# A change to a kernel

A Trainium2 kernel in Tile. Each change is traced through the code before it is run; then its result is given, and at the end why.

## The inputs

From the reference program:

~~~python
D_MODEL = 1024
BATCH = 1
SEQ = 512
DEPTH = 1
N_META = 16
EPS = 1e-6
DA_HEADS = 4
DA_HEAD_DIM = 64
DA_V_DIM = 2 * DA_HEAD_DIM
DA_WIDTH = DA_HEADS * DA_V_DIM
ROPE_THETA = 500000.0
ROPE_DIM = DA_HEAD_DIM // 4
Q_BLOCK = 128
GLA_HEADS = 4
GLA_DK = 64
GLA_DV = 128
GLA_WIDTH = GLA_HEADS * GLA_DV
GLA_GATE_RANK = 16
GLA_TAU = 16.0
GLA_CHUNK = 64
MIX_WIDTH = DA_WIDTH + GLA_WIDTH
IN_SIZES = (DA_HEADS * 2 * DA_HEAD_DIM, DA_HEADS * 2 * DA_HEAD_DIM, DA_WIDTH, GLA_HEADS * GLA_DK, GLA_HEADS * GLA_DK, GLA_WIDTH, GLA_WIDTH, GLA_GATE_RANK, GLA_GATE_RANK)
IN_WIDTH = sum(IN_SIZES)
PEER_HEADS = 8
PEER_NKEYS = 128
PEER_EXPERTS = PEER_NKEYS * PEER_NKEYS
PEER_KEY_DIM = 128
PEER_TOPK = 16
PEER_BLOCK = 256
GRID_W = 64
CTX_LEN = 256
D_FOURIER = 256
FOURIER_GROUPS = 4
D_CONV = 256
CONV_WIDTH = 31
N_NA_HEADS = 8
NA_HEAD_DIM = 64
D_NA = N_NA_HEADS * NA_HEAD_DIM
WIN_ROWS = 8
WIN_COLS = 16
QKV_START = D_FOURIER + 2 * D_CONV
KV_START = QKV_START + D_NA
N_MOD = 6
def setup_inputs(seed=0):
    out = dict(first_inputs(seed))
    for name, value in second_inputs(seed + 1).items():
        if name != "x":
            out[name + "_2"] = value
    return out
def setup_inputs(seed=0):
    import zlib
    import numpy as np
    out = dict(_drawn_inputs(seed))
    spreads = {}
    factors = {'da_subln_w': 3.25,
     'gla_gate_b_f': 2.976,
     'gla_gate_b_b': 3.168,
     'gla_norm_w': 3.85,
     'final_norm_w': 2.989,
     'norm1_g_2': 3.514,
     'conv_dw_b_2': 24.358,
     'conv_norm_g_2': 18.743,
     'conv_norm_b_2': 43.986,
     'conv_pw_b_2': 39.244,
     'na_rpb_2': 8.0,
     'norm2_g_2': 3.369,
     'ln2_w': 2.859}
    for name, (base, spread) in spreads.items():
        noise = np.random.default_rng([zlib.crc32(name.encode()), seed]).standard_normal(out[name].shape)
        drawn = base * np.exp(spread * noise) if base else spread * noise
        out[name] = jnp.asarray(drawn.astype(out[name].dtype))
    for name, factor in factors.items():
        out[name] = (out[name] * factor).astype(out[name].dtype)
    return out
~~~

## The kernel

This version passes the check below. Parts that the changes do not touch are left out, as marked.

~~~python
from contextlib import ExitStack
import numpy as np
import concourse.bass as bass
import concourse.tile as tile
from concourse import mybir
F32 = mybir.dt.float32
F32R = mybir.dt.float32r
BF16 = mybir.dt.bfloat16
I32 = mybir.dt.int32
U32 = mybir.dt.uint32
AF = mybir.ActivationFunctionType
OP = mybir.AluOpType
AX = mybir.AxisListType
PSUM = bass.MemoryType.PSUM
DRAM = bass.MemoryType.DRAM
D = 1024
KT = 8
N = 512
META = 16
T = N + META
EPS = 1e-6
LN_EPS = 1e-5
# ... lines 23 to 27 left out
COFF = {}
_o = 0
for _n, _w in COLS:
    COFF[_n] = (_o, _w)
    _o += _w
NCOL = _o
# ... lines 34 to 48 left out
    dq, dk, dv, gq, gk, gv, gr, zf, zb = np.split(w, np.cumsum([512, 512, 512, 256, 256, 512, 512, 16])[:8], axis=1)
    qk = np.concatenate([np.concatenate([gq[:, h * 64:h * 64 + 64], gk[:, h * 64:h * 64 + 64]], 1) for h in range(4)], 1)
    o['w1t'] = _ktile(np.concatenate([dq, dk, qk, gr], 1), 128)
    o['w1z'] = _ktile(np.concatenate([zf, zb], 1), 32)[0]
    o['w1v'] = np.concatenate([_ktile(dv, 512), _ktile(gv, 512)], 0).reshape(2, 128, 4, 1024).transpose(0, 2, 1, 3).copy()
    g2 = np.zeros((128, 4, 128), np.float32)
# ... lines 55 to 60 left out
    def col(v):
        return v.reshape(-1, 128).T
    gb = np.concatenate([i['gla_gate_b_f'][0].reshape(4, 64).T, i['gla_gate_b_b'][0].reshape(4, 64).T], 0)
    cols = dict(ln1=col(i['ln1_w'][0]), subln=col(i['da_subln_w'][0]), glanorm=col(i['gla_norm_w'][0]), gateb=gb,
                ln2=col(i['ln2_w'][0]), fin1=col(i['final_norm_w']), n1g=col(i['norm1_g_2'][0]),
                n2g=col(i['norm2_g_2'][0]), fin2=col(i['final_norm_g_2']), adab=col(i['ada_b_2'][0]),
                dwb=col(i['conv_dw_b_2'][0]), cng=col(i['conv_norm_g_2'][0]), cnb=col(i['conv_norm_b_2'][0]),
                pwb=col(i['conv_pw_b_2'][0]),
                dw=np.concatenate([i['conv_dw_w_2'][0][:, :128].T, i['conv_dw_w_2'][0][:, 128:].T], 1),
# ... lines 70 to 95 left out
    hf = np.zeros((128, 3), np.float32)
# ... lines 97 to 149 left out
def program(tc, a, dbg=None):
    dbg = dbg or {}
    nc = tc.nc
    V, S, PE, G = nc.vector, nc.scalar, nc.tensor, nc.gpsimd
    top = ExitStack()
    const = top.enter_context(tc.tile_pool(name="const", bufs=1))
    def dump(name, ap):
        if name in dbg:
            nc.sync.dma_start(dbg[name], ap)
    ident = const.tile([128, 128], F32, name="ident")
    nc.sync.dma_start(ident, a['ident'])
    cols = const.tile([128, NCOL], F32, name="cols")
    nc.sync.dma_start(cols, a['cols'])
    ones = const.tile([128, 128], F32, name="ones")
    V.memset(ones, 1.0)
    half = const.tile([128, 3], F32, name="half")
    nc.sync.dma_start(half, a['half'])
    biases = {}
    def cconst(v):
        if v not in biases:
            t = const.tile([128, 1], F32, name=f"c{len(biases)}")
            V.memset(t, v)
            biases[v] = t
        return biases[v]
    def col(name, k=0):
        o = COFF[name][0] + k
        return cols[:, o:o + 1]
    def mm3(out, lhs, rhs, first, last):
        PE.matmul(out, lhs[0], rhs[0], start=first, stop=False)
        PE.matmul(out, lhs[0], rhs[1], start=False, stop=False)
        PE.matmul(out, lhs[1], rhs[0], start=False, stop=last)
# ... lines 181 to 185 left out
    def split(hi, lo, raw):
        S.copy(hi, raw)
        V.tensor_sub(lo, raw, hi.bitcast(F32))
    def wsplit(pool, src, n=1024, bufs=4, tag="w", rbufs=3):
        raw = pool.tile([128, n], F32, name=tag + "raw", bufs=rbufs)
        nc.sync.dma_start(raw, src)
        hi = pool.tile([128, n], F32R, name=tag + "hi", bufs=bufs)
        lo = pool.tile([128, n], F32R, name=tag + "lo", bufs=bufs)
        split(hi, lo, raw)
        return hi, lo
    def rstd_of(pool, ps, n, feat, eps, tag="rs", bufs=1):
        y = pool.tile([128, n], F32, name=tag + "y", bufs=bufs)
        b = pool.tile([128, n], F32, name=tag + "b", bufs=bufs)
        S.activation(y, ps, AF.Ln, bias=cconst(eps), scale=1.0 / feat)
        S.activation(y, y, AF.Exp, scale=-0.5)
        V.tensor_mul(b, y, y)
        V.scalar_tensor_tensor(b, ps, eps * feat, b, op0=OP.add, op1=OP.mult)
        V.tensor_scalar(b, b, -0.5 / feat, 1.5, op0=OP.mult, op1=OP.add)
# ... lines 204 to 217 stand in the diff
    W2 = ap1.tile([128, 4, N], F32, name="W2")
    km = ap1.tile([128, 4, META], F32, name="km")
# ... lines 220 to 258 stand in the diff
                for k in range(KT):
                    w_ = (wh[:, k * 128:k * 128 + 128], wl[:, k * 128:k * 128 + 128])
                    for hf in range(2):
                        sl = slice(hf * 264, hf * 264 + 264)
                        mm3(p[:, hf, :264], w_, (xh[:, k, sl], xl[:, k, sl]), k == 0, k == KT - 1)
            else:
                p = psB()
# ... lines 266 to 275 stand in the diff
                S.activation(w1v[:, 0:264], p[:, 0, :264], AF.Copy, scale=half[:, 2:3])
                S.activation(w1v[:, 264:512], p[:, 1, :248], AF.Copy, scale=half[:, 2:3])
                w2v = W2[:, h]
                V.tensor_copy(w2v[0:64, 0:264], p[64:128, 0, :264])
                V.tensor_copy(w2v[0:64, 264:512], p[64:128, 1, :248])
                V.tensor_copy(km[0:64, h], p[64:128, 1, 248:264])
# ... lines 282 to 287 stand in the diff
            for k in range(KT):
                w_ = (wh[:, k * 32:k * 32 + 32], wl[:, k * 32:k * 32 + 32])
# ... lines 290 to 426 stand in the diff
            for h in range(2):
                p = psB()
                for b in range(4):
# ... lines 430 to 449 stand in the diff
                        for b in range(4):
                            sl = slice(b * 128, b * 128 + 128)
                            PE.matmul(p[:, sl], XK[:, h, sl], X[:, h, sl], start=True, stop=True)
                        p4 = p.rearrange("p (a b) -> p a b", a=4)
# ... lines 454 to 460 left out
                    elif s == 128:
                        p = psB()
                        for j in range(4):
                            i = j ^ 1
                            PE.matmul(p[:, j * 128:j * 128 + 128], XK[:, h, j * 128:j * 128 + 128],
                                      X[:, h, i * 128:i * 128 + 128], start=True, stop=True)
                        for j in range(4):
# ... lines 468 to 487 stand in the diff
            V.tensor_copy(sm[0:64, :, 0:META - 1], LG[0:64, hs, N + 1:T])
            d = 1
            while d < META:
                s2 = gp.tile([128, 2, META], F32, name="sm2", bufs=2)
                V.tensor_copy(s2, sm)
                V.tensor_add(sm[:, :, 0:META - d], s2[:, :, 0:META - d], s2[:, :, d:META])
                d *= 2
            S.activation(sm, sm, AF.Exp, scale=1.0 / 16)
            V.tensor_mul(sm, sm, km[:, hs])
            X = gp.tile([128, 2, N], F32, name="X", bufs=2)
# ... lines 498 to 519 stand in the diff
        PE.matmul(pn, ones, sq, start=k == 0, stop=k == KT - 1)
    hp_ = top.enter_context(tc.tile_pool(name="h", bufs=1, side="right"))
    h1 = hp_.tile([128, KT, N], F32, name="h1")
    hnp = ExitStack()
    hpool = hnp.enter_context(tc.tile_pool(name="hn", bufs=1, side="right"))
# ... lines 525 to 533 stand in the diff
            p = psB()
            for k in range(KT):
# ... lines 536 to 542 stand in the diff
            split(hn[0][:, k], hn[1][:, k], xp[:, k])
        for g in range(2):
            p = psB()
# ... lines 546 to 559 stand in the diff
    gnat = up.tile([128, 128], F32, name="gnat")
    iota = rp.tile([128, 128], F32, name="iota")
    nc.sync.dma_start(iota, a['iota'])
    ts = rp.tile([128, 4, 16, 16], F32, name="ts")
    ti = rp.tile([128, 4, 16, 16], U32, name="ti")
    with ExitStack() as es:
        wp = es.enter_context(tc.tile_pool(name="wq", bufs=1))
        skey = wp.tile([128, 16, 128], F32, name="skey")
        nc.sync.dma_start(skey, a['skey'])
        for j in range(16):
            wh, wl = wsplit(wp, a['peerq'][j], bufs=2)
# ... lines 571 to 591 left out
    def route(nt):
# ... lines 593 to 596 left out
        t1 = ts[:, nt, 1:16:2]
# ... lines 598 to 620 left out
        V.tensor_tensor(ab[1], bits[2], bits[3], op=OP.subtract)
        V.scalar_tensor_tensor(ab[1], bp2, 64.0, ab[1], op0=OP.is_lt, op1=OP.mult)
        V.tensor_tensor(ab[1], ab[1], bits[3], op=OP.add)
# ... lines 624 to 635 left out
        V.tensor_tensor(g, bs, bs[:, :, 0:1].to_broadcast([128, 8, 16]), op=OP.subtract)
        S.activation(g, g, AF.Exp)
        z = rp.tile([128, 8], F32, name="gz")
        V.reduce_sum(z, g, AX.X)
# ... lines 640 to 645 stand in the diff
        for j, t in enumerate((i1, i2, g)):
            PE.transpose(p[:, j * 128:j * 128 + 128], t, ident)
        trt = rp.tile([128, 3, 128], F32, name="trt", bufs=2)
        S.copy(trt, p[:, :384].rearrange("p (a b) -> p a b", a=3))
        neg = rp.tile([128, 2, 128], F32, name="neg", bufs=2)
        S.mul(neg, trt[:, 0:3:2], -1.0)
        for n0 in range(0, 128, 64):
            gs = rp.tile([128, 128, 64], F32, name="gs", bufs=2)
            for n1 in range(0, 64, 8):
                oa = rp.tile([128, 8, 128], F32, name="oa", bufs=2)
                ob = rp.tile([128, 8, 128], F32, name="ob", bufs=3)
                m = n0 + n1
                V.tensor_tensor(oa, iota[:, None, :].to_broadcast([128, 8, 128]),
# ... lines 659 to 665 stand in the diff
                        V.tensor_scalar(ob[:, q], iota, trt[:, 0, n:n + 1], trt[:, 2, n:n + 1], op0=OP.is_equal,
                                        op1=OP.mult)
                for q0 in range(0, 8, 4):
                    p = psR.tile([128, 512], F32, name="pg", bufs=4)
# ... lines 670 to 672 left out
            for q in range(0, 128, 32):
                nc.sync.dma_start(gd[q:q + 32, :, nt * 128 + n0:nt * 128 + n0 + 64].rearrange("a b n -> b a n"),
                                  gs[:, q:q + 32])
    for nt in range(3):
        spread(nt)
    i1, i2, g = route(3)
# ... lines 679 to 685 stand in the diff
    def prep_u(i):
        if i < 128:
            us[i] = wsplit(up, a['ut'][i], bufs=2, tag="u")
    def upass(i):
        wh, wl = us.pop(i)
# ... lines 691 to 706 left out
    vp = pe.enter_context(tc.tile_pool(name="vp", bufs=1))
    po = [[psO.tile([128, 512], F32, name=f"po{n}{d}") for d in range(2)] for n in range(3)]
    def prep_v(i):
# ... lines 710 to 713 left out
        wh, wl = wsplit(vp, a['v'][i * 128:i * 128 + 128], bufs=2, tag="v")
# ... lines 715 to 724 left out
    def vpass(i):
        wh, wl, ch, cl = vs.pop(i)
# ... lines 727 to 735 left out
        r = vp.tile([128, D], F32, name="gr", bufs=3)
        G.indirect_dma_start(r, None, src, bass.IndirectOffsetOnAxis(ap=idx[:, j:j + 1], axis=0))
        return r
    def gather_u(j):
        r = gath(a['u'], j)
        V.tensor_tensor_reduce(out=junk, in0=r, in1=hnat, scale=1.0, scalar=0.0, op0=OP.mult, op1=OP.add,
                               accum_out=aact[:, j:j + 1])
# ... lines 743 to 749 left out
    def gathers():
# ... lines 751 to 755 left out
        for j in range(128):
            gather_v(j)
            yield
    with tc.manual_schedule(engines={nc.vector.engine}):
# ... lines 760 to 772 stand in the diff
            if i >= NG - 1 and i < 127:
                upass(i + 1)
                prep_v(i + 1)
            vpass(i)
        for _ in gth:
            pass
    V.tensor_add(acc[0], acc[0], acc[1])
    for n in range(4):
        if n < 3:
            o = vp.tile([128, D], F32, name="gr", bufs=3)
# ... lines 783 to 786 left out
        for g in range(2):
            p = psU.tile([128, 512], F32, name="pu")
            for k in range(4):
                kk = 4 * g + k
# ... lines 791 to 795 left out
    dump('h2', h1)
    b2 = ExitStack()
    psx = ExitStack()
    ps = psx.enter_context(tc.tile_pool(name="ps2", bufs=1, space=PSUM))
# ... lines 800 to 826 stand in the diff
    V.tensor_add(mod, mod, cols[:, ab:ab + 48])
    V.tensor_add(modc, modc, cols[:, ab:ab + 16])
    scl = cp.tile([128, 3, KT], F32, name="scl")
    for j, (m, g) in enumerate(((mod[:, 8:16], 'n1g'), (modc[:, 8:16], 'n1g'), (mod[:, 32:40], 'n2g'))):
        o = COFF[g][0]
        V.scalar_tensor_tensor(scl[:, j], m, 1.0, cols[:, o:o + 8], op0=OP.add, op1=OP.mult)
    def modulated(pool, src, n, sc_, sh, hi, lo):
        pn = psB()
        for k in range(KT):
            norm_sum(pool, src[:, k], k, pn[:, :n])
        rs = rstd_of(pool, pn[:, :n], n, D, EPS)
# ... lines 838 to 842 left out
    with ExitStack() as es:
        fp = es.enter_context(tc.tile_pool(name="fin1", bufs=1))
        pn = psB()
        for k in range(KT):
            norm_sum(fp, h1[:, k], k, pn)
        rs = rstd_of(fp, pn, N, D, EPS)
# ... lines 849 to 852 left out
    np_ = nst.enter_context(tc.tile_pool(name="na", bufs=1))
    qz = np_.tile([128, 8, N], F32, name="qz")
# ... lines 855 to 865 left out
    with ExitStack() as es:
        lp = es.enter_context(tc.tile_pool(name="lat", bufs=1, side="right"))
        wp = es.enter_context(tc.tile_pool(name="w2", bufs=1, side="right"))
# ... lines 869 to 877 left out
        for j in (4, 5, 6, 7, 8, 9, 10, 11, 2, 3, 0, 1):
# ... lines 879 to 882 left out
            if j < 2:
                pv = p.rearrange("p (c r) -> p r c", r=8)
# ... lines 885 to 898 left out
        ws = [wsplit(wp, a['w2v'][c]) for c in range(4)]
# ... lines 900 to 915 left out
        ws = [wsplit(wp, a['w2u'][c]) for c in range(2)]
# ... lines 917 to 926 left out
    mixp = mp.enter_context(tc.tile_pool(name="mix2", bufs=1, side="right"))
    mix = [mixp.tile([128, KT, N], F32R, name=f"mx{j}") for j in range(2)]
    pc_ = "p (r c) -> p c r"
    with ExitStack() as es:
        vp = es.enter_context(tc.tile_pool(name="conv", bufs=1, side="right"))
# ... lines 932 to 949 left out
        rs = rstd_of(vp, p, N, 256, LN_EPS, tag="cr")
# ... lines 951 to 962 left out
        fp = es.enter_context(tc.tile_pool(name="fou", bufs=1, side="right"))
# ... lines 964 to 988 left out
        ap_ = es.enter_context(tc.tile_pool(name="natt", bufs=1, side="right"))
# ... lines 990 to 993 left out
            bias = ap_.tile([128, 256], F32, name="bias", bufs=4)
# ... lines 995 to 1030 left out
        with tc.tile_pool(name="dbgp", bufs=1) as dbp:
# ... lines 1032 to 1036 left out
        wp = es.enter_context(tc.tile_pool(name="wo2", bufs=1, side="right"))
# ... lines 1038 to 1046 left out
    with ExitStack() as es:
        lp = es.enter_context(tc.tile_pool(name="ml", bufs=1, side="right"))
        with ExitStack() as e2:
            hp2 = e2.enter_context(tc.tile_pool(name="ml1", bufs=1, side="right"))
# ... lines 1051 to 1055 left out
            sq = lp.tile([128, 32, N], F32, name="sq")
# ... lines 1057 to 1122 left out
~~~

## The check

Each version is built for the chip and then run in the instruction-level simulator with its race detector on. The run must end, and the outputs must be finite and agree with the reference within bounds. A version can fail by a data race, a semaphore race, a deadlock, NaN or inf, wrong values, a read of memory that it has not written, or a refusal by the build. The simulator fills memory that was never written with NaN and refuses most reads of bytes that still belong to an earlier tile. Tile gives a tile its slot at its first write; tiles of one tag take their slots in the order in which the code first writes them, while other ready work may be reordered; a deadlock over slots is found when the kernel is built.

## Change 1, to the kernel above

~~~diff
--- before.py
+++ after.py
@@ -204,14 +204,17 @@
         V.tensor_mul(y, y, b)
         return y
     act1 = ExitStack()
-    ap1 = act1.enter_context(tc.tile_pool(name="act1", bufs=1))
-    ps = act1.enter_context(tc.tile_pool(name="ps1", bufs=1, space=PSUM))
+    ap1 = act1.enter_context(tc.tile_pool(name="act1", bufs=1, side="right"))
+    ps1 = ExitStack()
+    ps = ps1.enter_context(tc.tile_pool(name="ps1", bufs=1, space=PSUM))
+    dram = top.enter_context(tc.tile_pool(name="dram", bufs=1, space=DRAM))
+    md = dram.tile([2, 6144], F32, name="md")
     def psA():
         return ps.tile([128, 2, 512], F32, name="psA", bufs=2)
     def psB():
         return ps.tile([128, 512], F32, name="psB", bufs=4)
-    qraw = ap1.tile([128, 4, N], F32, name="qraw")
-    kraw = ap1.tile([128, 4, T], F32, name="kraw")
+    qz = ap1.tile([128, 4, 2, N], F32, name="qz")
+    kr = ap1.tile([128, 4, T], F32, name="kr")
     dv = ap1.tile([128, 5, 512], F32, name="dv")
     gv = ap1.tile([128, 5, 512], F32, name="gv")
     W1 = ap1.tile([128, 4, N], F32, name="W1")
@@ -220,39 +223,115 @@
     gr = ap1.tile([128, 4, N], F32, name="gr")
     LG = ap1.tile([128, 4, T], F32, name="LG")
     lam = ap1.tile([128, 1], F32, name="lam")
-    V.memset(dv[:, 4, :], 0.0)
-    V.memset(gv[:, 4, :], 0.0)
-    V.memset(km, 0.0)
     with ExitStack() as es:
-        xp = es.enter_context(tc.tile_pool(name="xn", bufs=1, side="right"))
-        wp = es.enter_context(tc.tile_pool(name="w1", bufs=2, side="right"))
-        xT = xp.tile([128, KT, T], F32, name="xT")
-        for k in range(0, KT, 2):
-            nc.sync.dma_start(xT[:, k:k + 2], a['xT'][:, k:k + 2])
-        lv = xp.tile([128, 4, 64], F32, name="lv")
-        G.dma_start(lv, bass.AP(tensor=a['lamv'].tensor, offset=a['lamv'].offset, ap=[[0, 128], [64, 4], [1, 64]]))
-        lp = xp.tile([128, 2, 64], F32, name="lp")
-        V.tensor_mul(lp, lv[:, 0:4:2], lv[:, 1:4:2])
-        ls = xp.tile([128, 2], F32, name="ls")
-        V.reduce_sum(ls, lp, AX.X)
-        S.activation(ls, ls, AF.Exp)
-        V.tensor_sub(lam, ls[:, 0:1], ls[:, 1:2])
-        V.tensor_scalar(lam, lam, 0.8 - 0.6, -1.0, op0=OP.add, op1=OP.mult)
-        pn = psA()
-        for k in range(KT):
-            sq = xp.tile([128, T], F32, name="sq", bufs=2)
-            S.activation(sq, xT[:, k], AF.Square)
-            for hf in range(2):
-                PE.matmul(pn[:, hf, :264], ones, sq[:, hf * 264:hf * 264 + 264], start=k == 0, stop=k == KT - 1)
-        rs = rstd_of(xp, pn[:, :, :264], T, D, EPS)
+        xp = es.enter_context(tc.tile_pool(name="xn", bufs=1))
+        wp = es.enter_context(tc.tile_pool(name="w1", bufs=2))
         xh = xp.tile([128, KT, T], F32R, name="xh")
         xl = xp.tile([128, KT, T], F32R, name="xl")
-        for k in range(KT):
-            t = xp.tile([128, T], F32, name="xr", bufs=2)
-            V.scalar_tensor_tensor(t, xT[:, k], col('ln1', k), rs, op0=OP.mult, op1=OP.mult)
-            split(xh[:, k], xl[:, k], t)
+        sil = xp.tile([128, KT, 2], F32, name="sil")
+        def ada_load(j, kk):
+            w = wp.tile([128, 2, 512], F32, name="aw", bufs=4)
+            nc.sync.dma_start(w, a['ada'][j, kk].rearrange("p (a b) -> p a b", a=2))
+            return w
+        def ada_row(j, p, n):
+            r = wp.tile([2, 512], F32, name="ar", bufs=2)
+            S.copy(r[:n], p[:n])
+            nc.sync.dma_start(md[0:n, j * 512:j * 512 + 512], r[:n])
+        with ExitStack() as e2:
+            xq = e2.enter_context(tc.tile_pool(name="x0", bufs=1))
+            xT = xq.tile([128, KT, T], F32, name="xT")
+            for k in range(0, KT, 2):
+                nc.sync.dma_start(xT[:, k:k + 2], a['xT'][:, k:k + 2])
+            for j, n in enumerate(('c', 'cctx')):
+                o = COFF[n][0]
+                S.activation(sil[:, :, j], cols[:, o:o + 8], AF.Silu)
+            V.memset(dv[:, 4, :], 0.0)
+            V.memset(gv[:, 4, :], 0.0)
+            V.memset(km, 0.0)
+            G.memset(qz[64:128, :, 0], 0.0)
+            G.memset(qz[0:64, :, 1], 0.0)
+            lv = xq.tile([128, 4, 64], F32, name="lv")
+            G.dma_start(lv, bass.AP(tensor=a['lamv'].tensor, offset=a['lamv'].offset, ap=[[0, 128], [64, 4], [1, 64]]))
+            lp = xq.tile([128, 2, 64], F32, name="lp")
+            V.tensor_mul(lp, lv[:, 0:4:2], lv[:, 1:4:2])
+            ls = xq.tile([128, 2], F32, name="ls")
+            V.reduce_sum(ls, lp, AX.X)
+            S.activation(ls, ls, AF.Exp)
+            V.tensor_sub(lam, ls[:, 0:1], ls[:, 1:2])
+            V.tensor_scalar(lam, lam, 0.8 - 0.6, -1.0, op0=OP.add, op1=OP.mult)
+            pn = psA()
+            for k in range(KT):
+                sq = xq.tile([128, T], F32, name="sq", bufs=2)
+                S.activation(sq, xT[:, k], AF.Square)
+                for hf in range(2):
+                    PE.matmul(pn[:, hf, :264], ones, sq[:, hf * 264:hf * 264 + 264], start=k == 0, stop=k == KT - 1)
+            for j in range(2):
+                p = psB()
+                for kk in range(4):
+                    w = ada_load(j, kk)
+                    for k2 in range(2):
+                        k = 2 * kk + k2
+                        PE.matmul(p[:2], sil[:, k], w[:, k2], start=k == 0, stop=k == KT - 1)
+                ada_row(j, p, 2)
+            rs = rstd_of(xq, pn[:, :, :264], T, D, EPS)
+            for k in range(KT):
+                t = xq.tile([128, T], F32, name="xr", bufs=2)
+                V.scalar_tensor_tensor(t, xT[:, k], col('ln1', k), rs, op0=OP.mult, op1=OP.mult)
+                split(xh[:, k], xl[:, k], t)
+        sp = es.enter_context(tc.tile_pool(name="s1", bufs=1))
+        rope = sp.tile([128, 2, T], F32, name="rope")
+        nc.sync.dma_start(rope, a['rope'])
+        ropeP = sp.tile([128, 128], F32, name="ropeP")
+        nc.sync.dma_start(ropeP, a['ropeP'])
+        g2 = sp.tile([128, 4, 128], F32, name="g2")
+        nc.sync.dma_start(g2, a['g2'])
+        def ada_steps():
+            for j in range(2, 12):
+                n = 2 if j < 4 else 1
+                accs = [sp.tile([128, 512], F32, name=f"aa{q}", bufs=2) for q in range(n)]
+                for kk in range(4):
+                    w = ada_load(j, kk)
+                    for k2 in range(2):
+                        k = 2 * kk + k2
+                        for q in range(n):
+                            if k == 0:
+                                V.tensor_scalar(accs[q], w[:, k2], sil[:, k, q:q + 1], None, op0=OP.mult)
+                            else:
+                                V.scalar_tensor_tensor(accs[q], w[:, k2], sil[:, k, q:q + 1], accs[q], op0=OP.mult,
+                                                       op1=OP.add)
+                    yield
+                for q in range(n):
+                    p = psB()
+                    PE.matmul(p[:2], ones[:, :2], accs[q], start=True, stop=True)
+                    r = wp.tile([2, 512], F32, name="ar", bufs=2)
+                    S.copy(r[:1], p[:1])
+                    nc.sync.dma_start(md[q:q + 1, j * 512:j * 512 + 512], r[:1])
+        ada = ada_steps()
+        def ada_go(n):
+            for _ in range(n):
+                next(ada, None)
+        def halves(ap):
+            return ap.rearrange("p (a b) -> p a b", a=2)
+        def rotate(raw, j):
+            if j < 4:
+                p = psB()
+                PE.matmul(p, ropeP, raw[:, :N], start=True, stop=True)
+                t1 = sp.tile([128, T], F32, name="t1", bufs=2)
+                V.tensor_mul(t1[:, :N], p, rope[:, 1, :N])
+                V.tensor_mul(raw[:, :N], raw[:, :N], rope[:, 0, :N])
+                V.tensor_add(qz[0:64, j, 0], t1[0:64, :N], raw[0:64, :N])
+                V.tensor_add(qz[64:128, j, 1], t1[64:128, :N], raw[64:128, :N])
+            else:
+                p = psA()
+                for hf in range(2):
+                    PE.matmul(p[:, hf, :264], ropeP, raw[:, hf * 264:hf * 264 + 264], start=True, stop=True)
+                t1 = sp.tile([128, T], F32, name="t1", bufs=2)
+                V.tensor_mul(halves(t1), p[:, :, :264], halves(rope[:, 1]))
+                V.tensor_mul(raw, raw, rope[:, 0])
+                V.tensor_add(kr[:, j - 4], t1, raw)
+        later = []
         def projT(j):
-            wh, wl = wsplit(wp, a['w1t'][j])
+            wh, wl = wsplit(wp, a['w1t'][j], bufs=3)
             full = 4 <= j < 12
             if full:
                 p = psA()
@@ -266,10 +345,16 @@
                 for k in range(KT):
                     w_ = (wh[:, k * 128:k * 128 + 128], wl[:, k * 128:k * 128 + 128])
                     mm3(p, w_, (xh[:, k, :N], xl[:, k, :N]), k == 0, k == KT - 1)
+            while later:
+                later.pop()()
             if j < 4:
-                S.mul(qraw[:, j], p, 0.125)
+                raw = sp.tile([128, T], F32, name="raw", bufs=2)
+                S.mul(raw[:, :N], p, 0.125)
+                later.append(lambda: rotate(raw, j))
             elif j < 8:
-                S.copy(kraw[:, j - 4].rearrange("p (a b) -> p a b", a=2), p[:, :, :264])
+                raw = sp.tile([128, T], F32, name="raw", bufs=2)
+                S.copy(halves(raw), p[:, :, :264])
+                later.append(lambda: rotate(raw, j))
             elif j < 12:
                 h = j - 8
                 w1v = W1[:, h]
@@ -282,6 +367,7 @@
                 V.tensor_copy(w2v[64:128, :], w1v[0:64, :])
             else:
                 S.activation(gr[:, j - 12], p, AF.Silu)
+            ada_go(3)
         def projz():
             wh, wl = wsplit(wp, a['w1z'], 256, tag="wz", bufs=1, rbufs=1)
             p = psA()
@@ -290,137 +376,145 @@
                 for hf in range(2):
                     sl = slice(hf * 264, hf * 264 + 264)
                     mm3(p[:32, hf, :264], w_, (xh[:, k, sl], xl[:, k, sl]), k == 0, k == KT - 1)
-            z = xp.tile([128, T], F32, name="z")
-            V.memset(z, 0.0)
-            S.copy(z[:32].rearrange("p (a b) -> p a b", a=2), p[:32, :, :264])
-            g2 = xp.tile([128, 4, 128], F32, name="g2")
-            nc.sync.dma_start(g2, a['g2'])
-            for h in range(4):
-                p = psA()
-                for hf in range(2):
-                    PE.matmul(p[:, hf, :264], g2[:, h], z[:, hf * 264:hf * 264 + 264], start=True, stop=True)
-                zz = xp.tile([128, T], F32, name="zz", bufs=2)
-                e = xp.tile([128, T], F32, name="ze", bufs=2)
-                S.activation(zz.rearrange("p (a b) -> p a b", a=2), p[:, :, :264], AF.Identity, bias=col('gateb', h))
-                S.activation(e, zz, AF.Abs)
-                S.activation(e, e, AF.Exp, scale=-1.0)
-                S.activation(e, e, AF.Ln, bias=cconst(1.0))
-                V.scalar_tensor_tensor(LG[:, h], zz, 0.0, e, op0=OP.min, op1=OP.subtract)
+            z = sp.tile([128, T], F32, name="z")
+            G.memset(z, 0.0)
+            S.copy(halves(z[:32]), p[:32, :, :264])
+            def gates():
+                e = sp.tile([128, 4, T], F32, name="ze")
+                for h in range(4):
+                    p = psA()
+                    for hf in range(2):
+                        PE.matmul(p[:, hf, :264], g2[:, h], z[:, hf * 264:hf * 264 + 264], start=True, stop=True)
+                    S.activation(halves(LG[:, h]), p[:, :, :264], AF.Identity, bias=col('gateb', h))
+                    S.activation(e[:, h], LG[:, h], AF.Abs)
+                    S.activation(e[:, h], e[:, h], AF.Exp, scale=-1.0)
+                for h in range(4):
+                    S.activation(e[:, h], e[:, h], AF.Ln, bias=cconst(1.0))
+                    V.scalar_tensor_tensor(LG[:, h], LG[:, h], 0.0, e[:, h], op0=OP.min, op1=OP.subtract)
+            later.append(gates)
         def projV(j, dst):
-            ws = [wsplit(wp, a['w1v'][j, c]) for c in range(4)]
+            pp = [psB() for _ in range(4)] + [psA()[:, 0]]
+            for c in range(4):
+                wh, wl = wsplit(wp, a['w1v'][j, c], bufs=3)
+                for t in range(5):
+                    m = 128 if t < 4 else META
+                    tl = slice(t * 128, t * 128 + m)
+                    for k in (2 * c, 2 * c + 1):
+                        o = (k % 2) * 512
+                        mm3(pp[t][:m], (xh[:, k, tl], xl[:, k, tl]), (wh[:, o:o + 512], wl[:, o:o + 512]), k == 0,
+                            k == KT - 1)
+                ada_go(2)
             for t in range(5):
                 m = 128 if t < 4 else META
-                p = psB()
-                for k in range(KT):
-                    wh, wl = ws[k // 2]
-                    o = (k % 2) * 512
-                    tl = slice(t * 128, t * 128 + m)
-                    mm3(p[:m], (xh[:, k, tl], xl[:, k, tl]), (wh[:, o:o + 512], wl[:, o:o + 512]), k == 0, k == KT - 1)
-                S.copy(dst[:m, t], p[:m])
+                S.copy(dst[:m, t], pp[t][:m])
+        projz()
+        for j in range(8, 12):
+            projT(j)
+        projV(1, gv)
         for j in range(8):
             projT(j)
         projV(0, dv)
-        projz()
-        for j in range(8, 16):
+        for j in range(12, 16):
             projT(j)
-        projV(1, gv)
-    dump('qraw', qraw)
-    dump('kraw', kraw)
-    dump('dv', dv)
-    dump('LG', LG)
-    mixp = act1.enter_context(tc.tile_pool(name="mix", bufs=1))
-    mix = [mixp.tile([128, KT, N], F32R, name=f"mix{j}") for j in range(2)]
-    def headnorm(pool, p, wcol, extra, hi_dst, lo_dst):
-        sq = pool.tile([128, N], F32, name="hsq", bufs=2)
-        S.activation(sq, p, AF.Square)
-        pn = psB()
-        PE.matmul(pn, ones, sq, start=True, stop=True)
-        r = rstd_of(pool, pn, N, 128, EPS, tag="hr", bufs=2)
-        t = pool.tile([128, N], F32, name="ht", bufs=2)
-        pv = "p (r c) -> p c r"
-        V.scalar_tensor_tensor(t.rearrange("p (c r) -> p c r", r=8), p.rearrange(pv, r=8), wcol,
-                               r.rearrange(pv, r=8), op0=OP.mult, op1=OP.mult)
-        if extra is not None:
-            V.tensor_mul(t.rearrange("p (c r) -> p c r", r=8), t.rearrange("p (c r) -> p c r", r=8),
-                         extra.rearrange(pv, r=8))
-        split(hi_dst, lo_dst, t)
+        ada_go(999)
+    mrp = ExitStack()
+    mixr = mrp.enter_context(tc.tile_pool(name="mixr", bufs=1)).tile([128, KT, N], F32, name="mixr")
     with ExitStack() as es:
+        hn_ = es.enter_context(tc.tile_pool(name="hno", bufs=1, side="right"))
+        def headnorm(o, wcol, gates, dst):
+            sq = hn_.tile([128, 2, N], F32, name="hsq")
+            S.activation(sq, o, AF.Square)
+            pn = psA()
+            for h in range(2):
+                PE.matmul(pn[:, h], ones, sq[:, h], start=True, stop=True)
+            r = rstd_of(hn_, pn.rearrange("p a b -> p (a b)"), 2 * N, 128, EPS, tag="hr").rearrange("p (a b) -> p a b", a=2)
+            pv = "p h (r c) -> p h c r"
+            d = dst.rearrange("p h (c r) -> p h c r", r=8)
+            for h in range(2):
+                V.scalar_tensor_tensor(d[:, h], o.rearrange(pv, r=8)[:, h], wcol, r.rearrange(pv, r=8)[:, h], op0=OP.mult,
+                                       op1=OP.mult)
+                if gates is not None:
+                    V.tensor_mul(d[:, h], d[:, h], gates.rearrange(pv, r=8)[:, h])
         dp = es.enter_context(tc.tile_pool(name="da", bufs=1, side="right"))
-        rope = dp.tile([128, 2, T], F32, name="rope")
-        nc.sync.dma_start(rope, a['rope'])
-        ropeP = dp.tile([128, 128], F32, name="ropeP")
-        nc.sync.dma_start(ropeP, a['ropeP'])
         subw = dp.tile([128, 1], F32, name="subw")
         V.tensor_scalar(subw, col('subln'), 1.0 - (0.8 - 0.6), None, op0=OP.mult)
-        for h in range(4):
-            p = psB()
-            PE.matmul(p, ropeP, qraw[:, h], start=True, stop=True)
-            t1 = dp.tile([128, T], F32, name="t1", bufs=2)
-            t2 = dp.tile([128, T], F32, name="t2", bufs=2)
-            V.tensor_mul(t1[:, :N], p, rope[:, 1, :N])
-            V.tensor_mul(t2[:, :N], qraw[:, h], rope[:, 0, :N])
-            qz = dp.tile([128, 2, N], F32, name="qz", bufs=2)
-            V.memset(qz[64:128, 0], 0.0)
-            V.memset(qz[0:64, 1], 0.0)
-            V.tensor_add(qz[0:64, 0], t1[0:64, :N], t2[0:64, :N])
-            V.tensor_add(qz[64:128, 1], t1[64:128, :N], t2[64:128, :N])
-            p = psA()
-            for hf in range(2):
-                PE.matmul(p[:, hf, :264], ropeP, kraw[:, h, hf * 264:hf * 264 + 264], start=True, stop=True)
-            t1 = dp.tile([128, T], F32, name="t1", bufs=2)
-            t2 = dp.tile([128, T], F32, name="t2", bufs=2)
-            kr = dp.tile([128, T], F32, name="kr", bufs=2)
-            V.tensor_mul(t1.rearrange("p (a b) -> p a b", a=2), p[:, :, :264], rope[:, 1].rearrange("p (a b) -> p a b", a=2))
-            V.tensor_mul(t2, kraw[:, h], rope[:, 0])
-            V.tensor_add(kr, t1, t2)
-            aT = dp.tile([128, 5, N], F32, name="aT", bufs=1)
-            V.memset(aT[:, 4], 0.0)
-            for nt in range(4):
-                Z = dp.tile([128, 2], F32, name="Z", bufs=4)
-                nm = dp.tile([128, 2], F32, name="nm", bufs=4)
-                pc = []
-                for c in range(2):
-                    p = psA()
-                    for hf in range(2):
-                        PE.matmul(p[:, hf, :264], qz[:, c, nt * 128:nt * 128 + 128], kr[:, hf * 264:hf * 264 + 264],
-                                  start=True, stop=True)
-                    V.reduce_max(nm[:, c:c + 1], p[:, :, :264], AX.XY, negate=True)
-                    e = dp.tile([128, T], F32, name=f"e{c}", bufs=2)
-                    S.activation(e.rearrange("p (a b) -> p a b", a=2), p[:, :, :264], AF.Exp, bias=nm[:, c:c + 1],
-                                 accum_out=Z[:, c:c + 1])
-                    pc.append(e)
-                r = dp.tile([128, 2], F32, name="rZ", bufs=4)
-                V.reciprocal(r, Z)
-                V.tensor_mul(r[:, 1:2], r[:, 1:2], lam)
-                V.tensor_scalar(pc[0], pc[0], r[:, 0:1], None, op0=OP.mult)
-                V.scalar_tensor_tensor(pc[0], pc[1], r[:, 1:2], pc[0], op0=OP.mult, op1=OP.add)
-                pt = psB()
-                for kb in range(4):
-                    PE.transpose(pt[:, kb * 128:kb * 128 + 128], pc[0][:, kb * 128:kb * 128 + 128], ident)
-                S.copy(aT[:, 0:4, nt * 128:nt * 128 + 128], pt.rearrange("p (a b) -> p a b", a=4))
-                pt = psB()
-                PE.transpose(pt[:META, :128], pc[0][:, N:T], ident)
-                S.copy(aT[:META, 4, nt * 128:nt * 128 + 128], pt[:META, :128])
+        aTm = [dp.tile([128, N], F32, name=f"aTm{j}") for j in range(2)]
+        for t in aTm:
+            G.memset(t, 0.0)
+        ds = {}
+        def da_scores(i):
+            h, nt = divmod(i, 4)
+            Z = dp.tile([128, 2], F32, name="Z", bufs=4)
+            nm = dp.tile([128, 2], F32, name="nm", bufs=4)
+            pc = []
+            for c in range(2):
+                p = psA()
+                for hf in range(2):
+                    PE.matmul(p[:, hf, :264], qz[:, h, c, nt * 128:nt * 128 + 128], kr[:, h, hf * 264:hf * 264 + 264],
+                              start=True, stop=True)
+                V.reduce_max(nm[:, c:c + 1], p[:, :, :264], AX.XY, negate=True)
+                e = dp.tile([128, T], F32, name=f"e{c}", bufs=2)
+                S.activation(e.rearrange("p (a b) -> p a b", a=2), p[:, :, :264], AF.Exp, bias=nm[:, c:c + 1],
+                             accum_out=Z[:, c:c + 1])
+                pc.append(e)
+            r = dp.tile([128, 2], F32, name="rZ", bufs=4)
+            V.reciprocal(r, Z)
+            V.tensor_mul(r[:, 1:2], r[:, 1:2], lam)
+            S.activation(pc[0], pc[0], AF.Copy, scale=r[:, 0:1])
+            V.scalar_tensor_tensor(pc[0], pc[1], r[:, 1:2], pc[0], op0=OP.mult, op1=OP.add)
+            ds[i] = pc[0]
+        def da_turn(i):
+            h, nt = divmod(i, 4)
+            e = ds.pop(i)
+            if nt == 0:
+                ds['a', h] = dp.tile([128, 4, N], F32, name="aT", bufs=2)
+                ds['m', h] = psB()
+            pt = psB()
+            for kb in range(4):
+                PE.transpose(pt[:, kb * 128:kb * 128 + 128], e[:, kb * 128:kb * 128 + 128], ident)
+            PE.transpose(ds['m', h][:META, nt * 128:nt * 128 + 128], e[:, N:T], ident)
+            S.copy(ds['a', h][:, :, nt * 128:nt * 128 + 128], pt.rearrange("p (a b) -> p a b", a=4))
+            if nt == 3:
+                S.copy(aTm[h % 2][:META], ds['m', h][:META])
+        def da_out(i):
+            h, nt = divmod(i, 4)
+            if nt < 3:
+                return
             p = psB()
             for kb in range(5):
-                PE.matmul(p, dv[:, kb, h * 128:h * 128 + 128], aT[:, kb], start=kb == 0, stop=kb == 4)
-            headnorm(dp, p, subw, None, mix[0][:, h], mix[1][:, h])
-    with ExitStack() as es:
+                rhs = ds['a', h][:, kb] if kb < 4 else aTm[h % 2]
+                PE.matmul(p, dv[:, kb, h * 128:h * 128 + 128], rhs, start=kb == 0, stop=kb == 4)
+            if h % 2 == 0:
+                ds['o'] = dp.tile([128, 2, N], F32, name="do")
+            S.copy(ds['o'][:, h % 2], p)
+            if h % 2:
+                headnorm(ds['o'], subw, None, mixr[:, h - 1:h + 1])
+        def da_all():
+            for t in range(16 + 2):
+                if t < 16:
+                    da_scores(t)
+                if 0 <= t - 1 < 16:
+                    da_turn(t - 1)
+                if 0 <= t - 2:
+                    da_out(t - 2)
+                yield
         gp = es.enter_context(tc.tile_pool(name="gla", bufs=1, side="right"))
         sib = gp.tile([128, 6, 128], F32, name="sib")
         nc.sync.dma_start(sib, a['sib'])
-        for hp in range(2):
+        ATm = [gp.tile([128, 2, N], F32, name="ATm")]
+        G.memset(ATm[0], 0.0)
+        def gla_all():
+            for hp in range(2):
+                yield from gla_pair(hp)
+        def gla_pair(hp):
             hs = slice(2 * hp, 2 * hp + 2)
             P = gp.tile([128, 2, N], F32, name="P")
             Q = gp.tile([128, 2, N], F32, name="Q")
             V.tensor_copy(P[0:64], LG[0:64, hs, :N])
-            V.memset(P[64:128], 0.0)
+            G.memset(P[64:128], 0.0)
             V.tensor_copy(Q[64:128], LG[64:128, hs, :N])
-            V.memset(Q[0:64], 0.0)
-            tot = LG[:, hs, :N]
+            G.memset(Q[0:64], 0.0)
             AT = gp.tile([128, 2, 4, N], F32, name="AT", bufs=1)
-            ATm = gp.tile([128, 2, N], F32, name="ATm", bufs=1)
-            V.memset(ATm, 0.0)
             def diag(h):
                 full = AT[:, h]
                 return bass.AP(tensor=full.tensor, offset=full.offset, ap=[full.ap[0], [N + 128, 4], [1, 128]])
@@ -430,20 +524,10 @@
                     sl = slice(b * 128, b * 128 + 128)
                     PE.matmul(p[:, sl], W2[:, 2 * hp + h, sl], W1[:, 2 * hp + h, sl], start=True, stop=True)
                 S.copy(diag(h), p.rearrange("p (a b) -> p a b", a=4))
-            s = 1
-            while s <= 256:
-                nb = N // (2 * s)
-                def eo(ap, par):
-                    return ap.rearrange("p h (n t s) -> p h n t s", t=2, s=s)[:, :, :, par]
-                X = gp.tile([128, 2, N], F32, name="X", bufs=2)
-                XK = gp.tile([128, 2, N], F32, name="XK", bufs=2)
-                E = gp.tile([128, 2, N], F32, name="E", bufs=2)
-                S.activation(eo(E, 1), eo(P, 1), AF.Exp, scale=1.0 / 16)
-                S.activation(eo(E, 0), eo(Q, 0), AF.Exp, scale=1.0 / 16)
-                V.tensor_mul(eo(X, 1), eo(E, 1), eo(W1[:, hs], 1))
-                V.tensor_mul(eo(X, 0), eo(E, 0), eo(W2[:, hs], 0))
-                S.activation(eo(XK, 0), eo(X, 0), AF.Copy, scale=half[:, 0:1])
-                S.activation(eo(XK, 1), eo(X, 1), AF.Copy, scale=half[:, 1:2])
+            yield
+            def eo(ap, par, s):
+                return ap.rearrange("p h (n t s) -> p h n t s", t=2, s=s)[:, :, :, par]
+            def products(s, X, XK):
                 for h in range(2):
                     if s <= 64:
                         p = psB()
@@ -468,20 +552,39 @@
                             i = j ^ 1
                             S.copy(AT[:, h, j, i * 128:i * 128 + 128], p[:, j * 128:j * 128 + 128])
                     else:
-                        p = psA()
-                        for j in range(4):
-                            o = 256 if j < 2 else 0
-                            PE.matmul(p[:, j // 2, (j % 2) * 256:(j % 2) * 256 + 256], XK[:, h, j * 128:j * 128 + 128],
-                                      X[:, h, o:o + 256], start=True, stop=True)
-                        S.copy(AT[:, h, 0:2, 256:512], p[:, 0].rearrange("p (a b) -> p a b", a=2))
-                        S.copy(AT[:, h, 2:4, 0:256], p[:, 1].rearrange("p (a b) -> p a b", a=2))
+                        for g in range(2):
+                            p = psB()
+                            o = 256 if g == 0 else 0
+                            for j in range(2):
+                                jj = 2 * g + j
+                                PE.matmul(p[:, j * 256:j * 256 + 256], XK[:, h, jj * 128:jj * 128 + 128],
+                                          X[:, h, o:o + 256], start=True, stop=True)
+                            S.copy(AT[:, h, 2 * g:2 * g + 2, o:o + 256], p.rearrange("p (a b) -> p a b", a=2))
+            tot = LG[:, hs, :N]
+            prev = None
+            s = 1
+            while s <= 256:
+                nb = N // (2 * s)
+                X = gp.tile([128, 2, N], F32, name="X", bufs=2)
+                XK = gp.tile([128, 2, N], F32, name="XK", bufs=2)
+                E = gp.tile([128, 2, N], F32, name="E", bufs=2)
+                S.activation(eo(E, 1, s), eo(P, 1, s), AF.Exp, scale=1.0 / 16)
+                S.activation(eo(E, 0, s), eo(Q, 0, s), AF.Exp, scale=1.0 / 16)
+                V.tensor_mul(eo(X, 1, s), eo(E, 1, s), eo(W1[:, hs], 1, s))
+                V.tensor_mul(eo(X, 0, s), eo(E, 0, s), eo(W2[:, hs], 0, s))
+                S.activation(eo(XK, 0, s), eo(X, 0, s), AF.Copy, scale=half[:, 0:1])
+                S.activation(eo(XK, 1, s), eo(X, 1, s), AF.Copy, scale=half[:, 1:2])
                 t4 = tot.rearrange("p h (n t) -> p h n t", t=2)
-                V.tensor_add(eo(P, 1), eo(P, 1), t4[:, :, :, 0, None].to_broadcast([128, 2, nb, s]))
+                V.tensor_add(eo(P, 1, s), eo(P, 1, s), t4[:, :, :, 0, None].to_broadcast([128, 2, nb, s]))
                 if s < 256:
-                    V.tensor_add(eo(Q, 0), eo(Q, 0), t4[:, :, :, 1, None].to_broadcast([128, 2, nb, s]))
+                    V.tensor_add(eo(Q, 0, s), eo(Q, 0, s), t4[:, :, :, 1, None].to_broadcast([128, 2, nb, s]))
                     nt_ = gp.tile([128, 2, nb], F32, name=f"tot{s}")
                     V.tensor_add(nt_, t4[:, :, :, 0], t4[:, :, :, 1])
                     tot = nt_
+                if prev is not None:
+                    products(*prev)
+                prev = (s, X, XK)
+                yield
                 s *= 2
             sm = gp.tile([128, 2, META], F32, name="sm")
             V.memset(sm, 0.0)
@@ -498,22 +601,35 @@
             E = gp.tile([128, 2, N], F32, name="E", bufs=2)
             S.activation(E, P, AF.Exp, scale=1.0 / 16)
             V.tensor_mul(X, E, W1[:, hs])
+            products(*prev)
+            yield
             for h in range(2):
                 p = psB()
                 PE.matmul(p[:META], sm[:, h], X[:, h], start=True, stop=True)
-                S.copy(ATm[:META, h], p[:META])
+                S.copy(ATm[0][:META, h], p[:META])
+            yield
+            o = hn_.tile([128, 2, N], F32, name="ho")
             for h in range(2):
                 p = psB()
                 hh = 2 * hp + h
                 for kb in range(5):
-                    rhs = AT[:, h, kb] if kb < 4 else ATm[:, h]
+                    rhs = AT[:, h, kb] if kb < 4 else ATm[0][:, h]
                     PE.matmul(p, gv[:, kb, hh * 128:hh * 128 + 128], rhs, start=kb == 0, stop=kb == 4)
-                headnorm(gp, p, col('glanorm'), gr[:, hh], mix[0][:, 4 + hh], mix[1][:, 4 + hh])
-    if 'mix' in dbg:
-        with tc.tile_pool(name="dbgp", bufs=1) as dbp:
-            m = dbp.tile([128, KT, N], F32, name="m")
-            V.tensor_add(m, mix[0].bitcast(F32), mix[1].bitcast(F32))
-            dump('mix', m)
+                S.copy(o[:, h], p)
+            headnorm(o, col('glanorm'), gr[:, hs], mixr[:, 4 + 2 * hp:6 + 2 * hp])
+            yield
+        da, gla = da_all(), gla_all()
+        nd, ng = 18, 26
+        for t in range(ng):
+            next(gla, None)
+            while nd and (18 - nd) * ng < 18 * (t + 1):
+                next(da, None)
+                nd -= 1
+        for g in (da, gla):
+            for _ in g:
+                pass
+    act1.close()
+    dump('mixr', mixr)
     def norm_sum(pool, src, k, pn, tag="nsq"):
         sq = pool.tile([128, src.shape[-1]], F32, name=tag, bufs=2)
         S.activation(sq, src, AF.Square)
@@ -525,9 +641,12 @@
     hn = [hpool.tile([128, KT, N], F32R, name=f"hn{j}") for j in range(2)]
     hnat = hpool.tile([128, D], F32, name="hnat")
     with ExitStack() as es:
-        wp = es.enter_context(tc.tile_pool(name="wo", bufs=1, side="right"))
+        wp = es.enter_context(tc.tile_pool(name="wo", bufs=1))
+        mix = [wp.tile([128, KT, N], F32R, name=f"mix{j}") for j in range(2)]
         xp = wp.tile([128, KT, N], F32, name="xp")
         nc.sync.dma_start(xp, a['xTp'])
+        for k in range(KT):
+            split(mix[0][:, k], mix[1][:, k], mixr[:, k])
         pn = psB()
         for d in range(KT):
             wh, wl = wsplit(wp, a['wout'][d], bufs=2)
@@ -536,7 +655,9 @@
                 w_ = (wh[:, k * 128:k * 128 + 128], wl[:, k * 128:k * 128 + 128])
                 mm3(p, w_, (mix[0][:, k], mix[1][:, k]), k == 0, k == KT - 1)
             V.tensor_add(h1[:, d], p, xp[:, d])
-            norm_sum(wp, h1[:, d], d, pn)
+            if d:
+                norm_sum(wp, h1[:, d - 1], d - 1, pn)
+        norm_sum(wp, h1[:, KT - 1], KT - 1, pn)
         rs = rstd_of(wp, pn, N, D, EPS)
         for k in range(KT):
             V.scalar_tensor_tensor(xp[:, k], h1[:, k], col('ln2', k), rs, op0=OP.mult, op1=OP.mult)
@@ -546,14 +667,14 @@
             for k in range(4):
                 PE.transpose(p[:, k * 128:k * 128 + 128], xp[:, 4 * g + k, ND:], ident)
             S.copy(hnat[:, g * 512:g * 512 + 512], p)
-    act1.close()
+    mrp.close()
+    ps1.close()
     dump('h1', h1)
     pe = ExitStack()
     psU = pe.enter_context(tc.tile_pool(name="psU", bufs=2, space=PSUM))
     rt = ExitStack()
     psR = rt.enter_context(tc.tile_pool(name="psR", bufs=1, space=PSUM))
     up = pe.enter_context(tc.tile_pool(name="up", bufs=1))
-    dram = pe.enter_context(tc.tile_pool(name="dram", bufs=1, space=DRAM))
     gd = dram.tile([128, 128, ND], F32, name="gd")
     rp = rt.enter_context(tc.tile_pool(name="rp", bufs=1))
     idx = up.tile([128, 128], I32, name="idx")
@@ -640,6 +761,7 @@
         V.reciprocal(z, z)
         V.tensor_tensor(g, g, z[:, :, None].to_broadcast([128, 8, 16]), op=OP.mult)
         return res[0], res[1], g.rearrange("p a b -> p (a b)")
+    ACTB = (1, 4, 6)
     def spread(nt):
         i1, i2, g = route(nt)
         p = psR.tile([128, 512], F32, name="pg", bufs=4)
@@ -659,7 +781,7 @@
                                 trt[:, 1, m:m + 8, None].to_broadcast([128, 8, 128]), op=OP.is_equal)
                 for q in range(8):
                     n = m + q
-                    if n1 % 16:
+                    if (n1 // 8) % 8 in ACTB:
                         S.activation(ob[:, q], iota, AF.Abs, bias=neg[:, 0, n:n + 1])
                         S.activation(ob[:, q], ob[:, q], AF.Relu, scale=neg[:, 1, n:n + 1], bias=trt[:, 2, n:n + 1])
                     else:
@@ -679,7 +801,7 @@
     V.tensor_copy(gnat, g)
     V.scalar_tensor_tensor(i1, i1, 128.0, i2, op0=OP.mult, op1=OP.add)
     V.tensor_copy(idx, i1)
-    NG = 36
+    NG = 48
     ges = {}
     sd = dram.tile([NG, 128, ND], F32, name="sd")
     us, vs = {}, {}
@@ -760,13 +882,14 @@
         gth = gathers()
         prep_v(0)
         done, cost = 0, 0
-        total = (128 - NG) * 2 + NG
+        WV = 0.5
+        total = (128 - NG) * 2 + NG * WV
         for i in range(128):
             if i + 2 < 128 and i + 2 >= NG:
                 prep_u(i + 2)
             if i + 1 < NG:
                 prep_v(i + 1)
-            cost += 2 if i >= NG else 1
+            cost += 2 if i >= NG else WV
             while done < 256 * cost // total:
                 next(gth, None)
                 done += 1
@@ -800,27 +923,8 @@
     def psB():
         return ps.tile([128, 512], F32, name="psB", bufs=8)
     cp = b2.enter_context(tc.tile_pool(name="cond", bufs=1))
-    dram = b2.enter_context(tc.tile_pool(name="dram2", bufs=1, space=DRAM))
-    md = dram.tile([2, 6144], F32, name="md")
-    sil = cp.tile([128, KT, 2], F32, name="sil")
-    for j, n in enumerate(('c', 'cctx')):
-        o = COFF[n][0]
-        S.activation(sil[:, :, j], cols[:, o:o + 8], AF.Silu)
     mod = cp.tile([128, 48], F32, name="mod")
     modc = cp.tile([128, 16], F32, name="modc")
-    with ExitStack() as es:
-        wp = es.enter_context(tc.tile_pool(name="ada", bufs=1))
-        for j in range(12):
-            p = psB()
-            for kk in range(4):
-                w = wp.tile([128, 2, 512], F32, name="aw", bufs=4)
-                nc.sync.dma_start(w, a['ada'][j, kk].rearrange("p (a b) -> p a b", a=2))
-                for k2 in range(2):
-                    k = 2 * kk + k2
-                    PE.matmul(p[:2], sil[:, k], w[:, k2], start=k == 0, stop=k == KT - 1)
-            r = wp.tile([2, 512], F32, name="ar", bufs=2)
-            S.copy(r, p[:2])
-            nc.sync.dma_start(md[:, j * 512:j * 512 + 512], r)
     nc.sync.dma_start(mod, md[0].rearrange("(k p) -> p k", p=128))
     nc.sync.dma_start(modc, md[1, :2048].rearrange("(k p) -> p k", p=128))
     ab = COFF['adab'][0]
~~~

### Trace

1. Hunks in order.
 - act1 moves to the right side, ps1 gets its own stack, and the DRAM pool with `md` moves to `top`. `qraw/kraw` become `qz` [128,4,2,512] and `kr` [128,4,528].
 - The load phase gains `sil`, `aw`, `ar`, pool `x0`, pool `s1`, the generator `ada_steps`, and rotations and gates deferred through `later`.
 - `projV` holds four psB tiles plus one psA tile. The order of projections changes.
 - `mixr` replaces `mix`. DA and GLA become generators that are interleaved. `products` runs one level late.
 - The output projection splits `mixr` and delays `norm_sum` by one.
 - `ACTB`, `NG = 48` and `WV` alter balancing. The old ada block is removed.

2. SBUF, load phase, in bytes per partition.
 - act1: 16384+8448+10240+10240+8192+8192+256+8192+8448 = 78592, plus `lam`.
 - xn: 2×16896+64 = 33856.
 - w1: raw, hi and lo at 3×4096 each = 36864, wz 3072, aw 16384, ar 4096, together 60416.
 - s1: 4224+512+2048+4096+4096+4224+4224+2112+8448 = 33984.
 - The sum is 206848. The Trainium skill's SBUF page gives about 208 KiB usable, so about 6000 bytes remain for const. Two [128,128] tiles take 1024 there, `cols` takes four bytes a column, and the columns printed number about 200. `x0`, about 31 KB, shares the place of `s1`. It fits on what is printed.

3. SBUF, mixer phase.
 - act1 78592; hno 4×4096 = 16384; da 4096+8448+16384+4096+416 = 33440.
 - gla: 3072+4096+8192+16384+24576+4096+384 = 60800; mixr 16384.
 - The sum is 205600, and const comes on top, leaving between 5 and 6 KB. Lines 454 to 460 may hold a temporary and are left out, so this total is not fully formed. Nothing printed exceeds the limit.

4. Pool nesting. Right: act1, then hno, da, gla; `es` closes the last three before `act1.close()`, and `h` opens after. Left: xn, w1, x0 closed, s1, all closed; then mixr, wo closed, `mrp.close()`. Both are last in, first out. PSUM is 2×2 banks of psA and 4 of psB, eight in all, until `ps1.close()` precedes psU.

5. Does `lambda: rotate(raw, j)` see later values? `raw` and `j` are locals of one `projT` call, so each lambda keeps its own. projT(0) appends and projT(1) pops after its matmuls, before writing its own `raw` (bufs=2). rotate(7) is left over during projV(0) and is popped in projT(12). `gates` is popped in projT(8). Nothing remains in `later` at the end.

6. psA in that phase. projT(8) holds one psA while `gates` uses four in turn through the other slot; projT(5) holds one while rotate(4) uses the other. projV takes one, and no deferred work runs in it. Closed.

7. psB in projV: can `ada_go(2)` deadlock? projT(8..11) run 12 steps, so j=4 awaits its reduction. Trip c=0 first writes pp[0..3], all four slots, then step 13 asks for a fifth psB for `PE.matmul(p[:2], ones[:, :2], accs[q]...)`. It waits for `S.copy(dst[:m, t], pp[t][:m])`, which comes later in the code. The matmuls of c=1..3 write tiles that already have slots, and their weights use tags other than `aw`, `aa` and `ar`, so they are ready work and may go ahead. Step 17 adds j=5's reduction, and j=6 waits on `aa0`; neither is needed by projV. After the copies the slots come free. No cycle.

8. Are the ada values right? `accs` sums w·sil over k=0..7, and ones[:, :2] sums partitions, each row holding the same total. Row q goes to `md[q:q+1, j*512:...]`. j=0,1 write both rows through ada_row, j=2,3 both rows through q=0,1, and j=4..11 row 0. The later reads are md[0] and `md[1, :2048]`, exactly the columns written. `ada_go(999)` drains the generator: 40 yields. Tile orders the DRAM reads after those writes.

9. qz and kr. GpSimd zeroes [64:128,:,0] and [0:64,:,1], and rotate fills the opposite halves for j=0..3. kr is filled for j=4..7 over all 528 columns. Both operands of each add start on the same partition. GpSimd touches SBUF only. Every byte read by da_scores has a writer.

10. projV accumulation: k runs 0..7 across c with `start` only at k==0. Five groups are open at once, but each sits in its own bank, so by the Trainium skill's PSUM page one group's first matmul does not clear another's bits.

11. Long-lived psB `ds['m', h]`. First written at nt=0, copied at nt=3, with GLA psB tiles between. If slots were dealt in rotation, a tile four later would wait for it and the cycle would close. Tile takes slots from a free pool, so three slots keep circulating; each of those tiles is written and copied within one step. The four transposes fill 512 columns of rows 0..15 before the copy; a later transpose clears bits only and leaves the data.

12. aTm rows 16 onward stay zero from the memset, and `aTm[h % 2]` for h=2 is rewritten only after da_out of h=0. aT bufs=2: heads 0 and 1, then head 2 after head 0 is consumed. e0 and e1 at step t replace those of t-2, which were transposed at step t-1.

13. `products(*prev)`: at s=2 it uses s=1's X and XK while the new ones take the second slot; at s=256 it uses s=128's. After the loop X takes the slot s=128 freed, then products(256) runs. For g=0, blocks 0,1 get columns 256:512; for g=1, blocks 2,3 get 0:256. With the diagonal and j^1 blocks, AT is complete. `s` is now a parameter, as the printed uses need.

14. Yields: GLA gives 1+9+3 = 13 per pair, 26 in all; DA gives 18. Leftovers are drained. `headnorm` shares hsq, hry and hrb between both streams; each use finishes in one call, so first-write order has no loop. `rstd_of` reads 1024 contiguous fp32 over two banks, matching y's 1024. Destinations are mixr 0:2, 2:4, 4:6, 6:8.

15. Output projection: norm_sum gets d-1 for d=1..7 and then 7, so k=0 starts and k=7 stops. mix is split from mixr before use.

16. PEER: ACTB chooses between two forms of the same product. With NG=48, i=46 preps u48 and i=47 runs upass(48). Total is 160+24 = 184, and the costs sum to 184. `sd` scales with NG. The first 48 upasses lie in lines left out.

17. Weighing: the riskiest new accesses are the reduction psB inside projV and the held `ds['m', h]`; the first is closed by projV's own matmuls needing no new slot, the second by the free pool. Space is narrow, but the printed sums fit. No fault is established; the forecast is that the version passes.

Verdict before the run: it passes the check (chance of passing: 77 in 100).

### Result

The version passed the check.

## Why change 1 passed

A near version deadlocked:

~~~text
DeadlockException: Deadlock detected!
Tile ho_2227 (needed by I-2234, InstTensorCopy from kernel.py::618) is waiting for a slot of tag 'ho' (without tag= or offset=, a tile's tag is its name) of pool 'hno' (bufs=1); all of that tag's slots are held by ho_2048.
Tile X_2418 (needed by I-2423, InstTensorTensor from kernel.py::573) is waiting for a slot of tag 'X' (without tag= or offset=, a tile's tag is its name) of pool 'gla' (bufs=2); all of that tag's slots are held by X_2328, X_2367.
[cut]
~~~

From that version to this one:

~~~diff
--- before.py
+++ after.py
@@ -468,13 +468,13 @@
             e = ds.pop(i)
             if nt == 0:
-                ds['a'] = dp.tile([128, 4, N], F32, name="aT")
-                ds['m'] = psB()
+                ds['a', h] = dp.tile([128, 4, N], F32, name="aT", bufs=2)
+                ds['m', h] = psB()
             pt = psB()
             for kb in range(4):
                 PE.transpose(pt[:, kb * 128:kb * 128 + 128], e[:, kb * 128:kb * 128 + 128], ident)
-            PE.transpose(ds['m'][:META, nt * 128:nt * 128 + 128], e[:, N:T], ident)
-            S.copy(ds['a'][:, :, nt * 128:nt * 128 + 128], pt.rearrange("p (a b) -> p a b", a=4))
+            PE.transpose(ds['m', h][:META, nt * 128:nt * 128 + 128], e[:, N:T], ident)
+            S.copy(ds['a', h][:, :, nt * 128:nt * 128 + 128], pt.rearrange("p (a b) -> p a b", a=4))
             if nt == 3:
-                S.copy(aTm[h % 2][:META], ds['m'][:META])
+                S.copy(aTm[h % 2][:META], ds['m', h][:META])
         def da_out(i):
             h, nt = divmod(i, 4)
@@ -483,8 +483,8 @@
             p = psB()
             for kb in range(5):
-                rhs = ds['a'][:, kb] if kb < 4 else aTm[h % 2]
+                rhs = ds['a', h][:, kb] if kb < 4 else aTm[h % 2]
                 PE.matmul(p, dv[:, kb, h * 128:h * 128 + 128], rhs, start=kb == 0, stop=kb == 4)
             if h % 2 == 0:
-                ds['o'] = hn_.tile([128, 2, N], F32, name="ho")
+                ds['o'] = dp.tile([128, 2, N], F32, name="do")
             S.copy(ds['o'][:, h % 2], p)
             if h % 2:
~~~

The place that could most easily break is an accumulator that stays open across interleaved DA and GLA steps. `da_out` opens a tile at an even head, and its release comes in the next head's `headnorm`. By the `while nd` test, DA steps 0 to 8 precede pair 0's last GLA step, so head 0's tile (opened at DA step 5) is open and head 1's `headnorm` (step 9) comes afterwards.

In the near version that tile was `ho` from `hn_`, one slot, shared with GLA. The message names it: `ho_2227` waits, the slot held by `ho_2048`. The likely closing link, not named in the uncut part, is `hsq`, also one slot: GLA's is first written earlier in the code, so DA's `headnorm`, which would free `ho_2048`, must wait behind it. The `X` wait likely follows.

In this version `dp.tile([128, 2, N], F32, name="do")` gives DA its own slot. GLA's `ho` is written and consumed before the next GLA yield, so the shared `headnorm` tags never wait on an open accumulator. The deciding rule, stated in the check, is first writes in code order within a tag; the slot holder comes from the message.

On a chip. No chip run of this version is shown, and a pass in the simulator leaves that open.

The trace in hindsight. Step 14 came nearest: "each use finishes in one call" covers `hsq`, `hry` and `hrb`, yet it never asks which accumulator stays open between calls, so the separate `do` tag was counted in step 3 but not named as the protection. Step 17 ranks other places as riskiest.

Step 12 is false in "e0 and e1 ... which were transposed at step t-1": only `pc[0]`, the `e0` tile, is kept in `ds[i]` and transposed; `e1` is last read inside `da_scores`. The conclusion stands.

The byte totals recount correctly: 206848 and 205600. Step 2's column count and step 3's total leaned on left-out lines, as did step 16. The pass settles the space and slot doubts of steps 3, 7 and 11 for the build.

To carry over. When two generators are interleaved and share a one-slot tag, check whether one keeps its tile open across a yield while the other first writes that tag, and whether the releasing call needs another shared tag queued behind the waiter.
